# A change to a kernel

A Trainium2 kernel in raw Bass. Each change is traced through the code before it is run; then its result is given, and at the end why.

## The inputs

From the reference program:

~~~python
D_MODEL = 1024
BATCH = 1
SEQ = 512
DEPTH = 2
N_MIX_HEADS = 16
HEAD_DIM = D_MODEL // N_MIX_HEADS
N_HEADS_DIL = 6
DILATED_PAIRS = ((128, 1), (512, 4), (2048, 16))
N_HEADS_DIFF = 4
DIFF_QK_DIM = HEAD_DIM // 2
N_HEADS_SB = 6
D_MIX = (N_HEADS_DIL + N_HEADS_DIFF + N_HEADS_SB) * HEAD_DIM
IN_SIZES = (N_HEADS_DIL * HEAD_DIM,) * 3 + (N_HEADS_DIFF * 2 * DIFF_QK_DIM,) * 2 + (N_HEADS_DIFF * HEAD_DIM,) + (N_HEADS_SB * HEAD_DIM,) * 3
D_IN = sum(IN_SIZES)
D_FF = 2816
Q_BLOCK = 128
NORM_EPS = 1e-6
N_NORMS = 6
D_MIX_2 = D_MODEL
HG_WIDTH = D_MIX_2 // 2
HG_HEAD_DIM = 128
HG_HEADS = HG_WIDTH // HG_HEAD_DIM
HG_CHUNK = 64
NSA_WIDTH = D_MIX_2 - HG_WIDTH
NSA_HEAD_DIM = 64
NSA_HEADS = NSA_WIDTH // NSA_HEAD_DIM
NSA_KV_GROUPS = 2
NSA_HPG = NSA_HEADS // NSA_KV_GROUPS
CMP_BLOCK = 32
CMP_STRIDE = 16
CMP_HIDDEN = 128
SLC_BLOCK = 64
SLC_TOPK = 16
SLC_LOCAL = 2
WINDOW = 512
Q_BLOCK_2 = 64
N_BUCKETS = 32
MAX_DISTANCE = 128
ALPHA = (2.0 * DEPTH) ** 0.25
def setup_inputs(seed=0):
    out = dict(first_inputs(seed))
    for name, value in second_inputs(seed + 1).items():
        if name != "x":
            out[name + "_2"] = value
    return out
def setup_inputs(seed=0):
    import zlib
    import numpy as np
    out = dict(_drawn_inputs(seed))
    spreads = {}
    factors = {'diff_subln_gain': 3.321,
     'hg_lb_param_2': 4.544,
     'hg_norm_w_2': 8.0,
     'cmp_pos_k_2': 64.0,
     'cmp_pos_v_2': 47.011,
     'rel_bias_2': 8.0}
    for name, (base, spread) in spreads.items():
        noise = np.random.default_rng([zlib.crc32(name.encode()), seed]).standard_normal(out[name].shape)
        drawn = base * np.exp(spread * noise) if base else spread * noise
        out[name] = __import__('jax').numpy.asarray(drawn.astype(out[name].dtype))
    for name, factor in factors.items():
        out[name] = (out[name] * factor).astype(out[name].dtype)
    return out
~~~

## The kernel

This version passes the check below. Parts that the changes do not touch are left out, as marked.

~~~python
from contextlib import ExitStack
import math
import numpy as np
import concourse.bass as bass
from concourse import mybir
F32 = mybir.dt.float32
F32R = mybir.dt.float32r
BF16 = mybir.dt.bfloat16
ALU = mybir.AluOpType
ACT = mybir.ActivationFunctionType
AX_X = mybir.AxisListType.X
P = 128
S = 512
# ... lines 14 to 34 left out
NSA = 8
# ... lines 36 to 50 left out
def build(nc, t):
    ctx = ExitStack()
    with ctx:
        bank = [ctx.enter_context(nc.psum_tensor(f"bank{i}", [P, 512], F32)) for i in range(8)]
# ... lines 55 to 68 left out
        mats = at("mats", 26112, [P, 7, P])
# ... lines 70 to 135 left out
        o_taken = sem("o_taken")
        z_ready = sem("z_ready")
        z_abs = sem("z_abs")
# ... lines 139 to 151 left out
        early_out = sem("early_out")
# ... lines 153 to 212 left out
        onesD, blk64, negL, ident, negones = (mats[:, i, :] for i in (MEAN, HEAD_MEAN, NEG_FROM, IDENT, NEG1))
        def slot_sem(eng, n, i=0, per=0):
            eng.wait_ge(slot_in[n % NSLOT], i * (16 * per // NSLOT) + 16 * (n // NSLOT + 1))
        def landed(eng, n, i=0, per=0):
# ... lines 217 to 234 left out
        def product(eng, out, n, c0, c1, hi, lo, first, last, per=0):
# ... lines 236 to 239 left out
        def load(eng, n, src, width, i=0, per=0):
# ... lines 241 to 259 left out
        def hi(eng, n, width=WIDE, i=0, per=0):
# ... lines 261 to 270 left out
        def lo(eng, n, width=WIDE, i=0, per=0):
# ... lines 272 to 286 left out
        def add_squares(eng, r, m, i=0, per=0):
# ... lines 288 to 304 left out
        def pe_stat_out(eng, r, before, after, into):
            eng.wait_ge(sq_used, 8 * r + 7 + 2)
            eng.matmul(bank[6][:, :], onesD, acc, start=True, stop=False, skip_group_check=True)
            keep_warm(eng, before, into, S // 2)
            eng.wait_ge(sq_ready, 8 * r + 8)
            eng.matmul(bank[6][:, :], onesD, sq[:, 1, :], start=False, stop=True,
                       skip_group_check=True).then_inc(stat_ready, 1)
            keep_warm(eng, after, into)
        def pe_stat_in(eng, p, columns=False):
            eng.wait_ge(xsq_summed, p + 1)
            if columns:
                for tile in range(NT):
                    eng.matmul(bank[3][:, tile:tile + 1], acc[:, tile * P:(tile + 1) * P],
                               onesD[:, 0:1], start=True, stop=True, skip_group_check=True)
            eng.matmul(bank[6][:, :], onesD, acc, start=True, stop=True).then_inc(stat_ready, 1)
        def act_root(eng, q, eps, on=6):
            if on == 6:
                eng.wait_ge(stat_ready, q + 1)
            else:
                eng.wait_ge(sq_used, 8 * q + 8 + 2)
            eng.activation(lnv, bank[on][:, :], ACT.Ln, bias=eps).then_inc(ln_ready, 1)
            eng.wait_ge(ln_ready, q + 1)
            eng.activation(rs, lnv, ACT.Exp, scale=-0.5).then_inc(rs_ready, 1)
        def act_split(eng, xr, gains, fourth):
            for m in range(KD):
                if m == 4:
                    hi(eng, fourth)
                eng.wait_ge(x_ready, xr + m + 1)
                eng.activation(hH[:, m, :], xT[:, m, :], ACT.Copy, scale=gains[:, m:m + 1]).then_inc(h_hi, 1)
                eng.activation(yT[:, m, :], xT[:, m, :], ACT.Square).then_inc(xsq_ready, 1)
        def rest(eng, h0, m, gains):
            eng.wait_ge(h_hi, h0 + m + 1)
            if gains is None:
                eng.tensor_tensor(hL[:, m, :], xT[:, m, :], hH[:, m, :], ALU.subtract).then_inc(h_ready, 1)
            else:
                eng.scalar_tensor_tensor(hL[:, m, :], xT[:, m, :], gains[:, m:m + 1], hH[:, m, :],
                                         ALU.mult, ALU.subtract).then_inc(h_ready, 1)
        def scaled(eng, n, m, g):
            eng.scalar_tensor_tensor(yT[:, m, :], yT[:, m, :], g[:, m:m + 1], rs,
                                     ALU.mult, ALU.mult).then_inc(t_ready, 1)
        def moved(eng, n, m, b):
            eng.wait_ge(t_ready, n + m + 1)
            if b is None:
                eng.tensor_tensor(xT[:, m, :], xT[:, m, :], yT[:, m, :], ALU.add).then_inc(x_ready, 1)
            else:
                eng.tensor_scalar(xT[:, m, :], yT[:, m, :], b[:, m:m + 1], None, ALU.add).then_inc(x_ready, 1)
        def vector_lo(eng, n):
            eng.wait_ge(w_hi, n + 1)
            eng.wait_ge(w_lo, n)
            h, l = parts_of(n)
            eng.tensor_tensor(l, ring[:, n % NSLOT, :], h, ALU.subtract).then_inc(w_lo, 1)
        def dve_post(eng, q, n, g, third, h0=None, gains=None, b=None):
            vector_lo(eng, third)
            eng.wait_ge(rs_ready, q + 1)
            scaled(eng, n, 0, g)
            for m in range(KD + 1):
                if m < KD:
                    moved(eng, n, m, b)
                if m + 1 < KD:
                    scaled(eng, n, m + 1, g)
                if m >= 1 and h0 is not None:
                    rest(eng, h0, m - 1, gains)
            vector_lo(eng, third + 1)
        THIRD_BANKS = (4, 5)
        JOINT_BANKS = (0, 2, 1)
        def joint_of(eng, n, h0, banks):
            landed(eng, n + len(banks) - 1)
            for kc in range(KD):
                eng.wait_ge(h_hi, h0 + kc + 1)
                for u, b in enumerate(banks):
                    high, low = (v[:, kc * P:(kc + 1) * P] for v in parts_of(n + u))
                    eng.matmul(bank[b][:, :], high, hH[:, kc, :], start=(kc == 0), stop=False, skip_group_check=True)
                    eng.matmul(bank[b][:, :], low, hH[:, kc, :], start=False, stop=False, skip_group_check=True)
                eng.wait_ge(h_ready, h0 + kc + 1)
                for u, b in enumerate(banks):
                    mm = eng.matmul(bank[b][:, :], parts_of(n + u)[0][:, kc * P:(kc + 1) * P], hL[:, kc, :],
                                    start=False, stop=(kc == KD - 1), skip_group_check=True)
                    if kc == KD - 1:
                        mm.then_inc(slots_done, 1)
        def keep_warm(eng, times, into, columns=S):
            for _ in range(times):
                eng.matmul(bank[into][:, 0:columns], ident, mats[:, 0:columns // P, :], start=True, stop=True,
                           skip_group_check=True)
# ... lines 388 to 393 stand in the diff
                eng.wait_ge(sq_used, 8 * r + 9)
                if t:
                    eng.wait_ge(half_root, 1)
                eng.matmul(bank[6][:, at], onesD, acc[:, at], start=True, stop=False, skip_group_check=True)
                return
            if t:
                eng.wait_ge(sq_ready, 8 * r + 8)
            else:
                eng.wait_ge(half_sq, 1)
            eng.matmul(bank[6][:, at], onesD, sq[:, 1, at], start=False, stop=True,
                       skip_group_check=True).then_inc((half_stat, stat_ready)[t], 1)
        def pe_down_halves(eng, n, r, free):
            m = KD - 1
            free(eng, m)
            def part(s, t, between={}):
                at = HALVES[t]
                for b in range(DOWN[s]):
                    kc = sum(DOWN[0:s]) + b
                    if b in between:
                        between[b]()
                    mm = product(eng, bank[HALF_BANKS[t]][:, at], n + s, b * P, (b + 1) * P,
                                 guH[:, kc, at], guL[:, kc, at], kc == 0, kc == KF - 1)
                return mm
            landed(eng, n)
            part(0, 0)
            part(0, 1).then_inc(slots_done, 1)
            landed(eng, n + 1)
            part(1, 0)
            landed(eng, n + 2)
            part(2, 0, {5: lambda: pe_half_stat(eng, r, 0, False)}).then_inc(half_y, 1)
            part(1, 1, {2: lambda: pe_half_stat(eng, r, 0, True)}).then_inc(slots_done, 1)
            part(2, 1, {5: lambda: pe_half_stat(eng, r, 1, False)}).then_inc(slots_done, 1)
        def pe_enter_halves(eng, n, h0, banks, r):
            def piece(u, kc, t):
                at = HALVES[t]
                a, b = (v[:, kc * P:(kc + 1) * P] for v in parts_of(n + u))
                out, x, y = bank[banks[u]][:, at], hH[:, kc, at], hL[:, kc, at]
# ... lines 431 to 436 stand in the diff
                    if u == 0:
                        eng.wait_ge(half_hi, kc + 1)
                        eng.wait_ge(half_lo, kc + 1)
# ... lines 440 to 445 stand in the diff
                for u in range(3):
                    mm = piece(u, kc, 1 if kc < SPLIT else 2)
                    if kc == KD - 1:
                        mm.then_inc(slots_done, 1)
        def pe_ffn(eng, c, n0, h0, free, stat=None, norm=None, halves=None):
            def slot(i, k, u, per=0, banks=None):
                n = n0 + 2 * k + u
                landed(eng, n, i, 4)
                out = bank[k + 2 * u if banks is None else banks[u]]
                for kc in range(KD):
                    mm = product(eng, out[:, :], n, kc * P, (kc + 1) * P,
                                 hH[:, kc, :], hL[:, kc, :], kc == 0, kc == KD - 1, per)
                mm.then_inc(slots_done, 1)
            eng.wait_ge(g_free, KF * c + 2)
            if n0:
                joint_of(eng, n0, h0, JOINT_BANKS)
            slot(0, 1, 1)
            if stat is not None:
                pe_stat_in(eng, stat)
                for u in range(2):
                    slot(1, 0, u, 4, THIRD_BANKS)
                eng.wait_ge(g_scaled, KF * c + 2)
                eng.wait_ge(gsteps, 3 * KF * c + 2)
                for u in range(2):
                    slot(1, 1, u, 4)
            with eng.Fori(1 if stat is None else 2, KF // 2) as i:
                for k in range(2):
                    eng.wait_ge(g_free, i * 2 + (KF * c + k + 1))
                    for u in range(2):
                        slot(i, k, u, 4)
            n1 = n0 + 2 * KF
            def down(m, i=0, per=0, first=False):
                free(eng, m, i, per)
                kc = 0
                within = () if norm is None else pe_within(norm)
                for s, tiles_ in enumerate(DOWN):
                    n = n1 + 3 * m + s
                    landed(eng, n, i, 3 * per)
                    for b in range(tiles_):
                        if within and (m, kc) == (6, 6):
                            within[0](eng)
                        if within and (m, kc) == (7, KF - 2):
                            within[1](eng)
                        if first and kc in (0, KF - 2, KF - 1):
                            eng.wait_ge(g_free, KF * (c + 1) + 2 - (2, 1, 0)[(0, KF - 2, KF - 1).index(kc)])
                        mm = product(eng, bank[4 + m % 2][:, :], n, b * P, (b + 1) * P,
                                     guH[:, kc, :], guL[:, kc, :], kc == 0, kc == KF - 1)
                        kc += 1
                    mm.then_inc(slots_done, 1)
            down(0, first=True)
            down(1)
            with eng.Fori(0, 3 if norm is None and halves is None else 2) as i:
                down(2, i, 2)
                down(3, i, 2)
            if halves is not None:
                down(6)
                pe_down_halves(eng, n1 + 3 * (KD - 1), halves, free)
            if norm is not None:
                down(6)
                down(7)
        def rms_free(q):
            def wait(eng, m, i=0, per=0):
                if 8 * q + m >= 2:
                    eng.wait_ge(sq_ready, i * per + (8 * q + m - 1))
                    eng.wait_ge(y_done, i * per + (8 * q + m + 1))
            return wait
        def ln_free(q):
            def wait(eng, m, i=0, per=0):
                eng.wait_ge(y_done, i * per + (8 * q + m + 1))
            return wait
        def act_y(eng, r, n1, per_tile, m, i=0, per=0):
            eng.wait_ge(slots_done, i * (per * per_tile) + (n1 + per_tile * (m + 1)))
            eng.wait_ge(sq_used, i * per + (8 * r + m + 1))
            eng.activation(sq[:, m % 2, :], bank[4 + m % 2][:, :], ACT.Square).then_inc(sq_ready, 1)
        def dve_y(eng, r, m, i=0, per=0):
            add_squares(eng, r, m, i, per)
            dst = yT[:, m, :] if per == 0 else yT[:, bass.ds(i * per + m, 1), :].rearrange("p a s -> p (a s)")
            eng.tensor_copy(dst, bank[4 + m % 2][:, :]).then_inc(y_done, 1)
        def dve_ys(eng, r, halves=False):
# ... lines 525 to 573 left out
        def act_silu(eng, c, n0, stat=None):
# ... lines 575 to 653 left out
        def act_down(eng, n1, take, within=None, halves=False):
# ... lines 655 to 675 left out
        def act_ffn(eng, c, r, n0, q, halves=False):
# ... lines 677 to 735 left out
        def pe_proj_T(eng, n0, a, z, banks, h0=None, stat=None):
# ... lines 737 to 780 left out
        def pe_proj_N(eng, n0, banks, w=512, per=(2, 2, 2, 2), taken=None, after={}, between={}):
# ... lines 782 to 801 left out
        def dve_proj_N(eng, n0, banks, dst, w=512, slots=4, scale=None, order=range(NT)):
# ... lines 803 to 814 left out
        prob = [sc.take(S) for _ in range(4)]
# ... lines 816 to 842 left out
        def pe_soft(eng):
# ... lines 844 to 859 left out
            def turn(u):
# ... lines 861 to 863 left out
                for g in range(2):
# ... lines 865 to 867 left out
                    for j in range(i + 1):
                        mm = eng.transpose(bank[TURNED[g]][:, j * P:(j + 1) * P],
                                           prob[(first_map[u] + g) % PR][:, j * P:(j + 1) * P], ident)
                    mm.then_inc(p_turn, 1)
            def pv(pair):
                eng.wait_ge(p_back, 2 * NT * (pair + 1))
                if pair:
                    eng.wait_ge(o_taken, pair)
                for j in range(NT):
                    for g in range(2):
                        h = 2 * pair + g
                        mm = eng.matmul(bank[HEADS_OUT][g * DH:(g + 1) * DH, j * P:S],
                                        V1[:, j, h * DH:(h + 1) * DH], probT[:, g, j, j * P:S],
                                        start=(j == 0), stop=(j == NT - 1), skip_group_check=True)
# ... lines 882 to 905 left out
        def dve_soft(eng):
# ... lines 907 to 926 left out
            def take(pair):
                b = bank[HEADS_OUT][:, :]
                if pair < DIL // 2:
                    eng.wait_ge(o_hi, pair + 1)
                    eng.tensor_tensor(OUT_L[pair], b, OUT_H[pair], ALU.subtract).then_inc(o_taken, 1)
                else:
                    n = pair - DIL // 2
                    eng.wait_ge(d_rs, 2 * n + 2)
                    eng.scalar_tensor_tensor(dfull[:, n, :], b, subg, lnv, ALU.mult, ALU.mult).then_inc(o_taken, 1)
# ... lines 936 to 950 left out
                        if k >= PR:
                            eng.wait_ge(p_turn, 2 * (maps[k - PR][0] + 1))
                        eng.tensor_tensor_reduce(prob[k % PR][:, 0:w], bank[k % 4][:, 0:w],
                                                 tab1[:, 2 * pair + g, S - w:S], 1.0, 3.0e38, ALU.add, ALU.min,
                                                 stat[:, k % PR:k % PR + 1]).then_inc(p_max, 1)
                if 1 <= u <= len(units):
                    post(u - 1)
        def act_soft(eng):
            def back(u):
                pair, i = units[u]
                for g in range(2):
                    eng.wait_ge(p_turn, 2 * u + g + 1)
                    if pair and i == 0:
                        eng.wait_ge(o_ready, pair)
                    eng.activation(probT[:, g, 0:i + 1, i * P:(i + 1) * P],
                                   bank[TURNED[g]][:, 0:(i + 1) * P].rearrange("p (j s) -> p j s", j=i + 1),
                                   ACT.Copy).then_inc(p_back, 1)
            def take(pair):
                eng.wait_ge(o_ready, pair + 1)
                b = bank[HEADS_OUT][:, :]
                if pair < DIL // 2:
                    eng.activation(OUT_H[pair], b, ACT.Copy).then_inc(o_hi, 1)
                else:
                    if pair > DIL // 2:
                        eng.wait_ge(d_sum, pair - DIL // 2)
                    eng.activation(dsq, b, ACT.Square).then_inc(d_sq, 1)
            def root(n):
                eng.wait_ge(d_sum, n + 1)
                if n:
                    eng.wait_ge(o_taken, DIL // 2 + n)
                eng.activation(lnv, bank[3 + 3 * n][:, :], ACT.Ln, bias=EPS_RMS).then_inc(d_rs, 1)
                eng.wait_ge(d_rs, 2 * n + 1)
                eng.activation(lnv, lnv, ACT.Exp, scale=-0.5).then_inc(d_rs, 1)
            for u in range(len(units) + LAG + 1):
                if u < len(units):
                    w = (units[u][1] + 1) * P
                    for k in range(first_map[u], len(maps)):
                        if maps[k][0] != u:
                            break
                        eng.wait_ge(p_max, k + 1)
                        eng.activation(prob[k % PR][:, 0:w], prob[k % PR][:, 0:w], ACT.Exp, scale=-1.0,
                                       bias=stat[:, k % PR:k % PR + 1],
                                       accum_out=stat[:, 16 + k % PR:17 + k % PR]).then_inc(p_exp, 1)
                if LAG <= u < len(units) + LAG:
                    back(u - LAG)
                if late_done(u) is not None:
                    hi(eng, late_slot(late_done(u) + 2))
                if u - LAG >= NT and (u - LAG) % NT == 0:
                    take((u - LAG) // NT - 1)
                if u - LAG == NT * (DIL // 2 + 1) + 1:
                    root(0)
            root(1)
        def pool_diff(eng):
            for n in range(2):
                m = DIL // 2 + n
                eng.wait_ge(o_taken, m + 1)
                eng.tensor_copy(OUT_H[m], dfull[:, n, :]).then_inc(d_out, 1)
                eng.wait_ge(d_out, 2 * n + 1)
                eng.tensor_tensor(OUT_L[m], dfull[:, n, :], OUT_H[m], ALU.subtract).then_inc(d_out, 1)
        def zcols(a, c0, c1):
            return (c0 - 384, c1 - 384) if a == 3 else (c0, c1)
        Z_ORDER = (0, 1, 3, 2)
        def zb(h, a):
            return bank[3 * (h % 2) + [0, 1, 2, 1][a]]
        def z_pair(eng, pair, parts=(0, 1, 3, 2)):
            heads = (2 * pair, 2 * pair + 1)
            if pair:
                eng.wait_ge(z_w, 8 * pair)
            for a in parts:
                c0, c1 = zcols(a, a * P, S)
                for h in heads:
                    lo = (h % 2) * DH
                    eng.matmul(zb(h, a)[:, c0:c1], projT[lo:lo + DH, KC + pair, a * P:(a + 1) * P],
                               projT[lo:lo + DH, QC + pair, a * P:S], start=(a != 3), stop=False,
                               skip_group_check=True)
                for h in heads:
                    mm = eng.matmul(zb(h, a)[:, c0:c0 + P], matsb[:, 0, :], matsb[:, 1, :],
                                    start=False, stop=True, skip_group_check=True)
                    if a == 2:
# ... lines 1030 to 1035 stand in the diff
                        c0, c1 = zcols(a, b * P, S)
                        for part in (spH, spL):
                            mm = eng.matmul(zb(h, a)[:, c0:c1], negR[:, 0 if a == b else 1, :],
                                            part[:, h % 2, triangle(b):triangle(b) + (NT - b) * P],
                                            start=False, stop=True, skip_group_check=True)
                mm.then_inc(z_cum, 1)
            def pv(pair):
                eng.wait_ge(z_w, 8 * (pair + 1))
                eng.wait_ge(o_taken, 5 + pair)
                for a in range(NT):
                    for h in (2 * pair, 2 * pair + 1):
                        lo = (h % 2) * DH
                        mm = eng.matmul(bank[7][lo:lo + DH, a * P:S],
                                        V1[:, a, 640 + h * DH:640 + (h + 1) * DH],
                                        wts[:, h % 2, triangle(a):triangle(a) + (NT - a) * P],
                                        start=(a == 0), stop=(a == NT - 1), skip_group_check=True)
                        if a == NT - 1:
                            mm.then_inc(z_pv, 1)
            for pair in range(SB // 2):
                if pair:
                    z_pair(eng, pair)
                    pv(pair - 1)
                pe_early1(eng, 2 * pair)
                cum(2 * pair)
                pe_early1(eng, 2 * pair + 1, (0, 1))
                cum(2 * pair + 1)
                pe_early1(eng, 2 * pair + 1, (2, 3, 4))
            pv(SB // 2 - 1)
            for m in range(SB, KD):
                pe_early1(eng, m)
        def dve_stick(eng):
            def take(pair):
                eng.wait_ge(o_hi, DIL // 2 + pair + 1)
                eng.tensor_tensor(OUT_L[5 + pair], bank[7][:, :], OUT_H[5 + pair],
                                  ALU.subtract).then_inc(o_taken, 1)
            def softplus(h, a):
                c0, c1 = zcols(a, a * P, S)
                sp = softp[:, h % 2, triangle(a):triangle(a) + c1 - c0]
                eng.scalar_tensor_tensor(sp, zb(h, a)[:, c0:c1], 0.0, sp, ALU.max, ALU.add).then_inc(z_sp, 1)
            for h in range(SB):
                eng.wait_ge(z_ready, h + 1)
                eng.wait_ge(z_ln, h + 1)
                if h >= 2:
                    eng.wait_ge(z_cum, h - 1)
                softplus(h, Z_ORDER[0])
                for n, b in enumerate(Z_ORDER):
                    if n + 1 < NT:
                        softplus(h, Z_ORDER[n + 1])
                    sp, high, low = (v[:, h % 2, triangle(b):triangle(b) + (NT - b) * P] for v in (softp, spH, spL))
                    eng.wait_ge(z_sp, 4 * h + n + 1)
                    eng.tensor_copy(high, sp).then_inc(z_parts, 1)
                    eng.wait_ge(z_parts, 8 * h + 2 * n + 1)
                    eng.tensor_tensor(low, sp, high, ALU.subtract).then_inc(z_parts, 1)
                if h >= 2 and h % 2:
                    take(h // 2 - 1)
            take(2)
        def act_stick(eng):
            def first(h):
                eng.wait_ge(z_ready, h + 1)
                if h:
                    eng.wait_ge(z_ln, h)
                for a in range(NT):
                    c0, c1 = zcols(a, a * P, S)
                    t0 = triangle(a)
                    eng.activation(absz[:, t0:t0 + c1 - c0], zb(h, a)[:, c0:c1], ACT.Abs).then_inc(z_abs, 1)
                eng.wait_ge(z_abs, 4 * (h + 1))
                eng.activation(absz, absz, ACT.Exp, scale=-1.0).then_inc(z_exp, 1)
                eng.wait_ge(z_exp, h + 1)
                if h >= 2:
                    eng.wait_ge(z_parts, 8 * (h - 1))
                eng.activation(softp[:, h % 2, :], absz, ACT.Ln, bias=1.0).then_inc(z_ln, 1)
            def weights(h):
                eng.wait_ge(z_cum, h + 1)
                if h >= 2:
                    eng.wait_ge(z_pv, h - 1)
                for a in range(NT):
                    c0, c1 = zcols(a, a * P, S)
                    t0 = triangle(a)
                    eng.activation(wts[:, h % 2, t0:t0 + c1 - c0], zb(h, a)[:, c0:c1], ACT.Exp).then_inc(z_w, 1)
# ... lines 1115 to 1136 left out
        def pe_tile(eng, out, n0, per, m, made, parts_h, parts_l, qs=None):
# ... lines 1138 to 1150 left out
        A1_MADE = [(o_taken, 3), None, None, (d_out, 2), (d_out, 4)]
        B1_MADE = [(o_taken, 6), (o_taken, 7), (o_taken, 8)]
        def pe_early1(eng, m, qs=None):
            if m:
                eng.wait_ge(early_out, m)
# ... lines 1156 to 1158 left out
        def act_early1(eng, m):
            eng.wait_ge(*tile_end(n_out, A1, m, 0))
            eng.activation(early[:, m, :], bank[6][:, :], ACT.Copy).then_inc(early_out, 1)
# ... lines 1162 to 1168 left out
        def act_out1(eng):
            for m in range(KD):
# ... lines 1171 to 1174 left out
                if m in (1, 3, 5, 7):
                    hi(eng, n_out + A1 + 2 + (1, 3, 5, 7).index(m))
        def dve_out1(eng):
# ... lines 1178 to 1184 left out
            eng.wait_ge(early_out, KD)
# ... lines 1186 to 1206 left out
        def start_layer(block):
            names = sorted(nsem, key=lambda name: nsem[name].num)
            cuts = [0] + [names.index([n for n in names if n in found][k]) for k in (3, 6, 9)] + [len(names)]
# ... lines 1210 to 1220 left out
            def _(sp):
                clear(sp, 0)
            @block.scalar
            def _(act):
                clear(act, 1)
            @block.vector
            def _(dve):
                clear(dve, 2)
            @block.gpsimd
            def _(pool):
                clear(pool, 3)
        onehot, rb, rows8 = mix[0:33, 0:640], mix[0:33, 640:648], mix[0:8, 648:1288]
        def bias_table(first, count, step):
            return bass.AP(tensor=t["spread"].tensor, offset=first * 640 + P - 1,
                           ap=[[NSA * 640 - 1, P], [step * 640, count], [1, S]])
# ... lines 1236 to 1238 left out
        def pe_first(eng):
            def high(n, kc, v, first=False):
                return eng.matmul(bank[JOINT_BANKS[n]][:, :], parts_of(n)[0][:, kc * P:(kc + 1) * P], v[:, kc, :],
                                  start=first, stop=False, skip_group_check=True)
            def low(n, kc):
                return eng.matmul(bank[JOINT_BANKS[n]][:, :], parts_of(n)[1][:, kc * P:(kc + 1) * P], hH[:, kc, :],
                                  start=False, stop=(kc == KD - 1), skip_group_check=True)
# ... lines 1246 to 1269 left out
        with nc.Block() as block:
            @block.sync
            def _(sp):
# ... lines 1273 to 1277 left out
                sp.dma_start(mats[:, :, :], t["mats"]).then_inc(par_in, 16)
# ... lines 1279 to 1283 left out
                sp.dma_start(t["spread"], t["row"].unsqueeze(0).broadcast_to([P, NSA, 640])).then_inc(bias_out, 16)
                slot_sem(sp, 4)
            @block.tensor
            def _(pe):
                pe_first(pe)
            @block.scalar
            def _(act):
# ... lines 1291 to 1304 left out
            def _(dve):
# ... lines 1306 to 1314 left out
                dve.tensor_copy(matsb[:, 0, :], ident)
                dve.tensor_copy(matsb[:, 1, :], mats[:, MASK, :])
# ... lines 1317 to 1319 left out
            def _(pool):
# ... lines 1321 to 1343 left out
        for layer in range(DEPTH):
            with nc.Block() as block:
                @block.sync
                def _(sp):
# ... lines 1348 to 1362 left out
                def _(pe):
# ... lines 1364 to 1376 left out
                def _(act):
# ... lines 1378 to 1397 left out
                def _(dve):
# ... lines 1399 to 1437 left out
                def _(pool):
# ... lines 1439 to 1452 left out
        tab2 = mix[:, forget_at:forget_at + NSA * S].rearrange("p (h s) -> p h s", h=NSA)
# ... lines 1454 to 1565 left out
        def pe_compress(eng):
# ... lines 1567 to 1569 left out
            for kind, (w1, src) in enumerate(((w1k, winK), (w1v, winV))):
                for i in range(16):
                    mm = eng.matmul(bank[0][:, kind * 64:kind * 64 + 2 * NCMP], w1[:, i, :], src[:, i, :],
                                    start=(i == 0), stop=(i == 15), skip_group_check=True)
            mm.then_inc(c_hid, 1)
        def pe_compress_out(eng):
            eng.wait_ge(c_act, 1)
            for g in range(2):
                eng.matmul(bank[6][g * DH:(g + 1) * DH, 0:NCMP], w2k, chid[:, 0, g * NCMP:(g + 1) * NCMP],
                           start=True, stop=True, skip_group_check=True)
            for r in range(4):
                g = r % 2
                mm = eng.matmul(bank[7][32 * r:32 * r + NCMP, 0:DH], chid[:, 1, g * NCMP:(g + 1) * NCMP], w2v,
                                start=True, stop=True, skip_group_check=True)
# ... lines 1584 to 1608 left out
        def pe_turn(eng, j, kcs=range(KD)):
# ... lines 1610 to 1619 left out
        def pe_hgrn_turn(eng):
            eng.wait_ge(f_act, 8)
            for h in range(HG):
                for b in range(NT):
                    mm = eng.transpose(bank[K_BANKS[h]][:, b * P:(b + 1) * P], kN[:, b, h * P:(h + 1) * P], ident)
                mm.then_inc(k_turn, 1)
        def pe_hgrn_suffix(eng):
# ... lines 1627 to 1630 left out
            for b in range(3):
                eng.matmul(bank[SUF_BANKS[b]][:, :], mats[:, AFTER, :], LF[:, b, :],
# ... lines 1633 to 1677 left out
        def pe_hgrn(eng):
# ... lines 1679 to 1681 left out
            def scores(u):
# ... lines 1683 to 1687 left out
                for l in range(LEVELS):
# ... lines 1689 to 1695 left out
                    for k, q, w in tiles:
                        eng.matmul(out[k:k + QUART, at + q:at + q + w], KL[:, u % 2, l, k:k + QUART],
                                   QR[:, u % 2, l, q:q + w], start=True, stop=True, skip_group_check=True)
                for k in range(0, P, QUART):
                    mm = eng.matmul(bank[3][k:k + QUART, 3 * P + k:3 * P + k + QUART],
                                    kT[:, h, b * P + k:b * P + k + QUART],
                                    projT[:, HQ + h, b * P + k:b * P + k + QUART], start=True, stop=True,
                                    skip_group_check=True)
# ... lines 1704 to 1721 left out
            def output(u):
# ... lines 1723 to 1729 left out
                mm = eng.matmul(o, HV[:, b, h * P:(h + 1) * P], scs[:, u % 2, :], start=True,
                                stop=(b == 0), skip_group_check=True)
                if b:
                    n = 3 * h + b - 1
                    eng.wait_ge(st_ready, n + 1)
                    mm = eng.matmul(o, ST[:, n % 4, :], QI[:, u % 4, :], start=False, stop=True,
                                    skip_group_check=True)
# ... lines 1737 to 1833 left out
                            eng.wait_ge(u_ready, n + 1)
                            if n >= 4:
                                eng.wait_ge(ho_ready, (n - 4) // 3 * NT + (n - 4) % 3 + 2)
                            if b == 0:
                                eng.tensor_copy(ST[:, n % 4, :], bank[7][:, 0:P]).then_inc(st_ready, 1)
                            else:
                                eng.wait_ge(st_ready, n)
                                eng.scalar_tensor_tensor(ST[:, n % 4, :], ST[:, (n - 1) % 4, :],
                                                         E[:, u % 2, 1023:1024], bank[7][:, 0:P],
                                                         ALU.mult, ALU.add).then_inc(st_ready, 1)
                if u >= 8 and u % NT == 0:
                    dve_head_out(eng, u // NT - 2)
        def pool_hgrn(eng):
            def gated(h, part):
                full = projT[:, HGT + h, :]
                if part == 0:
                    eng.wait_ge(hout, h + 1)
                    eng.wait_ge(silu_g, 4)
                    eng.tensor_tensor(full, tmp[:, h % 2, :], full, ALU.mult).then_inc(hmix, 1)
                elif part == 1:
                    eng.wait_ge(hmix, 3 * h + 1)
                    eng.tensor_copy(guH[:, HQ + h, :], full).then_inc(hmix, 1)
                else:
                    eng.wait_ge(hmix, 3 * h + 2)
                    eng.tensor_tensor(guH[:, HGT + h, :], full, guH[:, HQ + h, :], ALU.subtract).then_inc(hmix, 1)
            eng.wait_ge(k_back, 4)
            for u in range(HU + 1):
                if late2_done(u) is not None:
                    n = n_in2 + T2_SLOT[T2_EARLY + late2_done(u)] + 2
                    lo(eng, n, width(n))
                if u >= 9 and (u - 9) % NT < 3:
                    gated((u - 9) // NT, (u - 9) % NT)
            for u in range(HU + 1, HU + 8):
                if (u - 9) % NT < 3:
                    gated((u - 9) // NT, (u - 9) % NT)
        sc.at = both_at
        pslot = [sc.take(4 * S).rearrange("p (w g s) -> p w g s", w=2, g=2) for _ in range(2)]
        pslot.append(mix[:, span_at:span_at + 4 * S].rearrange("p (w g s) -> p w g s", w=2, g=2))
        probS = sc.take(4096)
        probC = projT[:, KCM:KCM + 2, :]
        pslot_c = sc.take(4 * P).rearrange("p (r m n) -> p r m n", r=2, m=2)
        st3 = sc.take(64)
        least, sums, recip = ([st3[:, 6 * (3 * k + r):6 * (3 * k + r) + 6] for r in range(3)] for k in range(3))
        pT = [probS.rearrange("p (w j s) -> p w j s", w=2, j=NT), yflat.rearrange("p (w j s) -> p w j s", w=2, j=NT)]
        NU = 4 * NT
        CMP, SLC, WIN = range(3)
        MADE = ((CMP, 0), (SLC, 1), (CMP, 1), (SLC, 0), (WIN, 1), (WIN, 0))
        READ = ((SLC, 1), (CMP, 0), (CMP, 1), (SLC, 0), (WIN, 1), (WIN, 0))
        WRITTEN = (2, 3, 3, 4, 5, 6)
        FREED = (3, 1, 3, 4, 5, 6)
        def cw(i):
            return 8 * i + 7
        def cmp_slot(u, g):
            hp, i = divmod(u, NT)
            at = 64 * (i % 2) + 32 * g
            return pslot_c[:, hp % 2, i // 2, at:at + cw(i)]
        def score_bank(w, g, m):
            if w == CMP:
                return bank[4][:, 64 * g:64 * g + m]
            return bank[2 * (w - 1) + g][:, 0:m]
        def pe_nsa(eng):
            eng.wait_ge(tp_free, 13)
            eng.wait_ge(dec_exp, 2 * HU)
            eng.wait_ge(a_mask, A_MASKS * HU)
            eng.wait_ge(hout, HG - 1)
            def scores(u):
                hp, i = divmod(u, NT)
                n = (i + 1) * P
                if i == 0:
                    eng.wait_ge(tp_free, 13 + hp)
                for o, (w, g) in enumerate(MADE):
                    lo = g * DH
                    keys = (kcmp[lo:lo + DH, 0:cw(i)], projT[lo:lo + DH, KSL, 0:n], projT[lo:lo + DH, KWI, 0:n])[w]
                    if u:
                        eng.wait_ge(p_max, 6 * (u - 1) + FREED[o])
                    if w == CMP and g == 1:
                        eng.wait_ge(s_ready, 6 * u + 1)
                    eng.matmul(score_bank(w, g, cw(i) if w == CMP else n), projT[lo:lo + DH, NQ + hp, i * P:(i + 1) * P],
                               keys, start=True, stop=True).then_inc(s_ready, 1)
# ... lines 1913 to 1918 stand in the diff
                        eng.wait_ge(p_back, 4 * (u - 1) + (2 * g + 2 if (u - 1) % NT < 2 else g + 3))
                    if i >= 2 and w == WIN:
                        eng.wait_ge(p_back, 4 * u + g + 1)
                    for j in range(i + 1):
                        mm = eng.transpose(bank[5 + g][:, (at + j) * P:(at + j + 1) * P],
                                           pslot[u % 3][:, w - 1, g, j * P:(j + 1) * P], ident)
                    mm.then_inc(p_turn, 1)
            def turn_cmp(hp):
                eng.wait_ge(c_norm, 4 * hp + 4)
                for m in range(2):
                    mm = eng.transpose(bank[4][:, (2 + m) * P:(3 + m) * P], pslot_c[:, hp % 2, m, :], ident)
                mm.then_inc(c_turn, 1)
            def pv(hp):
                eng.wait_ge(p_back, 16 * (hp + 1))
                eng.wait_ge(c_back, hp + 1)
                eng.wait_ge(early_out, EARLY_BEFORE[hp])
                o = bank[7]
                for w in range(2):
                    for j in range(NT):
                        for g in range(2):
                            lo = g * DH
                            eng.matmul(o[lo:lo + DH, j * P:S], vg[:, j, w * P + lo:w * P + lo + DH],
                                       pT[g][:, w, j, j * P:S], start=(w == 0 and j == 0), stop=False,
                                       skip_group_check=True)
                for i in (0, 2, 1, 3):
                    if i == 1:
                        mm.then_inc(c_half, 1)
                        eng.wait_ge(c_half, hp + 1)
                    for g in range(2):
                        lo, row = g * DH, 64 * (i % 2) + 32 * g
                        mm = eng.matmul(o[lo:lo + DH, i * P:(i + 1) * P], vcmp[row:row + cw(i), 0:DH],
                                        probC[row:row + cw(i), hp % 2, i // 2 * P:(i // 2 + 1) * P], start=False,
                                        stop=(i == NT - 1), skip_group_check=True)
                mm.then_inc(o_ready, 1)
            scores(0)
            pe_hgrn_last(eng)
            scores(1)
            pe_early2(eng, 0, (0, 1, 2))
            eng.wait_ge(hout, HG)
            for u in range(NU):
                if u + 2 < NU:
                    scores(u + 2)
                if u % NT == NT - 1:
                    turn_cmp(u // NT)
                turn(u, SLC)
                if u % NT < 2:
                    turn(u, WIN)
                if u and u % NT == 0:
                    pv(u // NT - 1)
                if u == 0:
                    pe_early2(eng, 0, (3,))
                if u == 1:
                    eng.wait_ge(early_out, 1)
                    eng.matmul(bank[7][:, :], onesD, early2(0), start=True, stop=True).then_inc(mean_out, 1)
                if u in EARLY2_AT:
                    pe_early2(eng, EARLY2_AT.index(u) + 1)
                if u % NT >= 2:
                    turn(u, WIN)
            pv(NSA // 2 - 1)
        EARLY2_AT = (2, 6, 7, 10, 11, 14, 15)
        guess = sq[:, 1, :]
        EARLY_BEFORE = [1 + sum(u < 4 * (hp + 1) for u in EARLY2_AT) for hp in range(NSA // 2)]
        A2 = B2 = 4
        A2_MADE = [(hmix, 3 * h + 3) for h in range(HG)]
        B2_MADE = [(o_taken, 1 + hp) for hp in range(NSA // 2)]
        def early2(m):
            return early[:, m, :] if m < 4 else early_more[:, m - 4, :]
        def pe_early2(eng, m, qs=None):
            if m == 1:
                eng.wait_ge(mean_kept, 1)
            elif m:
                eng.wait_ge(early_out, m)
            elif qs[0] == 0:
                eng.wait_ge(hrs, 2 * HG - 1)
            for k, hp in enumerate(range(3)):
                if m == 1 + sum(u < 4 * (hp + 1) for u in EARLY2_AT):
                    eng.wait_ge(o_taken, hp + 1)
            pe_tile(eng, bank[7][:, :], n_out2, A2, m, A2_MADE, [guH[:, HQ + h, :] for h in range(HG)],
                    [guH[:, HGT + h, :] for h in range(HG)], qs)
        def dve_early2(eng, m):
            eng.wait_ge(*tile_end(n_out2, A2, m, 0))
            eng.scalar_tensor_tensor(early2(m), xT[:, m, :], ALPHA, bank[7][:, :],
                                     ALU.mult, ALU.add).then_inc(early_out, 1)
        def dve_early2_mid(eng, m):
# ... lines 2003 to 2005 left out
            eng.wait_ge(early_out, m + 1)
# ... lines 2007 to 2044 left out
        def dve_nsa(eng):
# ... lines 2046 to 2049 left out
            def post(u):
# ... lines 2051 to 2063 left out
                for w in (SLC, WIN):
# ... lines 2065 to 2073 left out
            def take(hp):
                eng.wait_ge(o_hi, hp + 1)
                eng.tensor_tensor(hL[:, HG + hp, :], bank[7][:, :], hH[:, HG + hp, :], ALU.subtract).then_inc(o_taken, 1)
            for u in range(NU + 2):
                if u < NU:
# ... lines 2079 to 2098 left out
                if u == NU + 1:
                    back_cmp(NSA // 2 - 1)
                if u == 0:
                    dve_head_out(eng, HG - 1)
                if u - 2 in EARLY2_AT:
                    dve_early2(eng, EARLY2_AT.index(u - 2) + 1)
                if 1 <= u <= NU:
# ... lines 2106 to 2108 left out
                if u - 2 in EARLY2_AT:
                    dve_early2_mid(eng, EARLY2_AT.index(u - 2) + 1)
                if u >= 6 and (u - 2) % NT == 0:
                    take((u - 2) // NT - 1)
            take(NSA // 2 - 1)
        def act_nsa(eng):
# ... lines 2115 to 2134 left out
            for u in range(NU + 2):
                if u < NU:
# ... lines 2137 to 2148 left out
                if 1 <= u <= NU:
                    back(u - 1)
                if u in (4, 9, 13):
                    hi(eng, n_out2 + 2 + (4, 9, 13).index(u))
        def dve_sum(eng, q, n1, per_tile, m, i=0, per=0):
# ... lines 2154 to 2163 left out
        def add_output(eng, m, i=0, per=0):
# ... lines 2165 to 2171 left out
        def pe_within(q):
            def shift(eng):
                eng.wait_ge(acc_steps, OUT_SUMS + SHIFT)
                eng.matmul(bank[6][:, :], onesD, acc, start=True, stop=True,
                           skip_group_check=True).then_inc(shift_ready, 1)
            def sums(eng):
# ... lines 2178 to 2181 left out
                eng.matmul(bank[6][:, :], onesD, acc if q == 0 else yT[:, KD - 2, :], start=True, stop=False,
                           skip_group_check=True)
                eng.wait_ge(c_sum, 7 * q + 7)
                eng.matmul(bank[7][:, :], onesD, sqsum, start=True, stop=False, skip_group_check=True)
            return shift, sums
        def pe_layer_norm(eng, q, joint=True):
            if joint:
                keep_warm(eng, 1, 3, S // 2)
            eng.wait_ge(y_done, 8 * q + 8 + 2)
            eng.matmul(bank[6][:, :], onesD, yT[:, KD - 1, :], start=False, stop=True,
                       skip_group_check=True).then_inc(e_ready, 1)
            eng.wait_ge(c_sq, 8 * q + 8)
            eng.matmul(bank[7][:, :], onesD, sq[:, 0, :], start=False, stop=True,
                       skip_group_check=True).then_inc(v_ready, 1)
            if joint:
                keep_warm(eng, 4, 3)
# ... lines 2198 to 2236 left out
        def dve_ln(eng, q, g, last=False):
# ... lines 2238 to 2262 left out
        def act_square(eng, q, m):
            if q == 0:
                eng.wait_ge(y_done, m + 3)
            else:
                eng.wait_ge(c_ready, CENTERED.index(m) + 1)
# ... lines 2268 to 2272 left out
        def act_ln(eng, q, b, third, last=False):
# ... lines 2274 to 2302 left out
        for layer in range(DEPTH):
# ... lines 2304 to 2306 left out
            with nc.Block() as block:
                @block.sync
                def _(sp):
# ... lines 2310 to 2340 left out
                def _(pe):
# ... lines 2342 to 2366 left out
                def _(act):
# ... lines 2368 to 2414 left out
                def _(dve):
# ... lines 2416 to 2450 left out
                def _(pool):
# ... lines 2452 to 2467 left out
def constants():
# ... lines 2469 to 2477 left out
    mats = np.zeros((7, P, P), np.float32)
    mats[0] = -1.0
    mats[1] = 1.0 / D
    mats[2] = (j // DH == k // DH) / DH
    mats[3] = -1.0 * (j >= k)
    mats[4] = np.eye(P)
    mats[5] = j > k
    mats[6] = np.where(j >= k, -BIG, 0.0)
    return table1, np.ascontiguousarray(mats.transpose(1, 0, 2))
# ... lines 2487 to 2509 left out
def laid_out(x, norm_gains, w_ffn_gate, w_ffn_up, w_ffn_down, w_in, w_out, diff_lambda, diff_subln_gain, **second):
    a = {}
    a["xT"] = x[0].T.reshape(KD, P, S).transpose(1, 0, 2)
    a["table1"], a["mats"] = constants()
# ... lines 2514 to 2563 left out
def laid_out_2(a, w_in_2, hg_lb_param_2, hg_norm_w_2, cmp_pos_k_2, cmp_w1_k_2, cmp_w2_k_2, cmp_pos_v_2,
# ... lines 2565 to 2567 left out
    a["bias_rows"] = np.concatenate([onehot, np.concatenate([rel_bias_2, np.ones((1, NSA), np.float32)])], 1)
# ... lines 2569 to 2593 left out
def kernel(**inputs):
# ... lines 2595 to 2600 left out
    t["spread"] = nc.dram_tensor("spread", (P, NSA, 640), F32).ap()
    t["row"] = nc.dram_tensor("row", (NSA, 640), F32).ap()
# ... lines 2603 to 2607 left out
~~~

## The check

Each version is built for the chip and then run in the instruction-level simulator with its race detector on. The run must end, and the outputs must be finite and agree with the reference within bounds. A version can fail by a data race, a semaphore race, a deadlock, NaN or inf, wrong values, a read of memory that it has not written, or a refusal by the build. The simulator fills memory that was never written with NaN and refuses most reads of bytes that still belong to an earlier tile. The race detector takes semaphore waits and drains, with what follows from them, as order. Queue order serves between TensorE's matmuls and transposes, except in the row-tile case below; on another engine it does not order a compute instruction's write after an earlier compute instruction's read, whatever the distance. It also counts as data races, when nothing orders them, two engines on one PSUM bank and 32-partition quadrant, reads included; two matmuls from different row tiles of one tiling mode into one bank and quadrant; and two Pool instructions in which different Q7 cores both read or both write the same 16 partitions, the cores being counted from each operand's start partition. A wait on an engine's compute instruction covers its earlier compute instructions. Most reads of SBUF or PSUM bytes last written under another tensor's name are refused, padding included.

## Change 1, to the kernel above

~~~diff
--- before.py
+++ after.py
@@ -388,6 +388,7 @@
         HALVES = (slice(0, S // 2), slice(S // 2, S), slice(0, S))
         SPLIT = 3
         HALF_BANKS = (5, 3)
+        WARM_BANK = 7
         def pe_half_stat(eng, r, t, squared):
             at = HALVES[t]
             if not squared:
@@ -431,6 +432,7 @@
                 eng.matmul(out, a, x, start=(kc == 0 and t == 0), stop=False, skip_group_check=True)
                 eng.matmul(out, a, y, start=False, stop=False, skip_group_check=True)
                 return eng.matmul(out, b, x, start=False, stop=(kc == KD - 1), skip_group_check=True)
+            keep_warm(eng, 3, WARM_BANK, S // 2)
             for u in range(3):
                 landed(eng, n + u)
                 for kc in range(SPLIT):
@@ -440,6 +442,7 @@
                     piece(u, kc, 0)
                     if (u, kc) == (0, 1):
                         pe_half_stat(eng, r, 1, True)
+            keep_warm(eng, 4, WARM_BANK, S // 2)
             for kc in range(KD):
                 eng.wait_ge(h_hi, h0 + kc + 1)
                 eng.wait_ge(h_ready, h0 + kc + 1)
@@ -1030,6 +1033,9 @@
                         mm.then_inc(z_ready, 1)
         def pe_stick(eng):
             def cum(h):
+                if h == 0:
+                    eng.wait_ge(o_taken, 5)
+                    keep_warm(eng, 3, 7)
                 for n, b in enumerate(Z_ORDER):
                     eng.wait_ge(z_parts, 8 * h + 2 * n + 2)
                     for a in range(b + 1):
@@ -1913,6 +1919,10 @@
             def turn(u, w):
                 i = u % NT
                 at = 2 * (w - 1) if i < 2 else 0
+                if u == NU - 2 and w == SLC:
+                    eng.wait_ge(o_taken, NSA // 2 - 1)
+                    eng.wait_ge(early_out, EARLY2_AT.index(u) + 1)
+                    keep_warm(eng, 3, 7)
                 for g in range(2):
                     eng.wait_ge(p_norm, 4 * u + 2 * (w - 1) + g + 1)
                     if u and w == SLC:
~~~

### Trace

1. The hunks in order.
 - `WARM_BANK = 7` is a new Python name.
 - In `pe_enter_halves`, three `keep_warm` matmuls of 256 columns go into bank 7 before the first pieces.
 - Four more of the same go between the SPLIT pieces and the KD loop.
 - In `cum`, at h == 0, there is a wait for `o_taken` 5, then three 512-column matmuls into bank 7.
 - In `turn`, at u == 14 with SLC, there are waits for `o_taken` 3 and `early_out` 6, then three 512-column matmuls into bank 7.
 No semaphore gains an increment.

2. Operands. `keep_warm` multiplies `ident` by `mats[:, 0:columns // P, :]`. For 256 columns that is 2 blocks of 128, and for 512 it is 4 of the 7 blocks. The output is `bank[into][:, 0:columns]`, at most 512 fp32, which is one 2 KiB bank, the Trainium skill's limit for one matmul. `mats` is loaded by `sp.dma_start(mats[:, :, :], t["mats"])`, and the same helper already runs with both widths. The operands are legal and written.

3. Does hunk 2 or 3 destroy a live accumulation? A start=True matmul clears the bits of its whole bank on the 32-partition quadrants that it writes. The pieces at SPLIT = 3 leave partial sums open in `bank[banks[u]]` while the four warm matmuls run. `HALF_BANKS` holds 5 and 3, `down` uses 4 and 5, and the statistic is in bank 6. Gate and up products use `bank[k + 2 * u]`, banks 0 to 3, and the third pair 4 and 5. The caller's `banks` for `pe_enter_halves` is left out; the printed triple of the same role is `JOINT_BANKS = (0, 2, 1)`. No printed line puts a piece in bank 7.

4. Is another engine reading bank 7 at that time? Readers of bank 7 include the softmax, stick-breaking and NSA takes, the HGRN state update, the early tiles, and layer-norm statistics. None belongs to the FFN and its entry. `act_root(..., on)` can read a bank other than 6, but its callers are left out. The later mixer matmul writes to bank 7 are on the same PE queue, where matmuls complete in program order. No conflict follows from printed lines.

5. Hunk 4, first trip. Pair 0 runs `pe_early1(eng, 0)`, then `cum(0)`. DIL // 2 is 3, with two differential pairs, so `dve_soft` takes 5 pairs and its last take raises `o_taken` to 5. That take waits for `d_rs` 4, which ACT posts after its Square of the same bank and both roots, so both engines' reads are behind the wait. `pv(0)` itself waits `o_taken` 5 + 0 before writing bank 7.

6. Could the earlier wait deadlock? `A1_MADE` ends with `(d_out, 4)`, and the Pool posts that only after `o_taken` 5. The early tile in front of `cum(0)` therefore leans on the same event, although the body of `pe_tile` is left out. The five takes depend on `pe_soft` and not on `cum`, so the count is reachable. For h = 1 to 5 the branch is skipped.

7. Between this warm-up and `pv(0)`, `zb` uses banks 0 to 5 and the early tile bank 6. `pv(0)` begins with start=True at a == 0 over `0:S`, on both 64-partition halves, so no identity product survives.

8. Hunk 5: NU = 16, so u = 14, and `EARLY2_AT.index(14)` is 5, giving `early_out` 6. Bank 7's users before that point are `pe_early2(5)` at u = 11 and `pv(2)` at u = 12. The DVE evacuates tile 5 at its u = 13 (13 - 2 = 11), the sixth increment. `take(2)` runs at DVE u = 14 and raises `o_taken` to 3; it waits `o_hi` 3, so ACT's read is covered too.

9. Is there a cycle at u = 14? DVE iteration 14 handles scores(14), issued by PE at u = 12, and `post(13)`, whose turns PE passed at u = 13. `p_norm` for unit 14 can come only from `post(14)`, in iteration 15, if that helper makes it; its lines are partly left out. The turn already waited on that later point. Afterwards `pe_early2(6)` waits `early_out` 6 and `o_taken` 3, the same two counts (1 + 5 = 6 for hp = 2). Neither needs turn(14), and nothing writes bank 7 in between.

10. Row tiles: `pv` uses short-row `vcmp` matmuls in bank 7, whereas the warm matmuls use all 128 rows. The `o_taken` 3 wait comes after that group's `o_ready`, so the two are ordered. `pe_early2(6)` next follows with full-row operands.

11. Weighing: the riskiest access is bank 7 in `pe_enter_halves`, which has no wait; the bank assignments leave it idle, subject to unseen callers. The u = 14 writes are closed by `eng.wait_ge(o_taken, NSA // 2 - 1)` and the `early_out` wait. The forecast is a pass.

Verdict before the run: it passes the check (chance of passing: 82 in 100).

### Result

The version passed the check. It also gave the right result on a Trainium2 chip.

## Why change 1 passed

A near version failed with a data race:

~~~text
PsumBankConflict: PSUM bank conflict (core 0): PE WRITE(bank2) and the earlier Activation READ(bank2) both use PSUM bank 2, partitions 0-31, and nothing orders them: the earlier instruction is Activation instruction #284 and engine PE is only synchronized with Activation instructions through #281.
Prior Instruction I-4173 : ACT Activation out=[dt.float32@mix_73_set+20416:[[25552, 128], [1, 256]]] in=[dt.float32@bank2_set+256:[[512, 128], [1, 256]], 0, 1, 0] func=ActivationFunctionType.Abs  update:S[z_abs]++1
[cut]
~~~

From that version to this one:

~~~diff
--- before.py
+++ after.py
@@ -1035,5 +1035,6 @@
             def cum(h):
                 if h == 0:
-                    keep_warm(eng, 6, 2, S // 2)
+                    eng.wait_ge(o_taken, 5)
+                    keep_warm(eng, 3, 7)
                 for n, b in enumerate(Z_ORDER):
                     eng.wait_ge(z_parts, 8 * h + 2 * n + 2)
@@ -1919,9 +1920,9 @@
                 i = u % NT
                 at = 2 * (w - 1) if i < 2 else 0
+                if u == NU - 2 and w == SLC:
+                    eng.wait_ge(o_taken, NSA // 2 - 1)
+                    eng.wait_ge(early_out, EARLY2_AT.index(u) + 1)
+                    keep_warm(eng, 3, 7)
                 for g in range(2):
-                    if u == NU - 2 and w == WIN and g == 0:
-                        for _ in range(12):
-                            eng.matmul(bank[4][:, P:2 * P], ident, mats[:, 0, :], start=True, stop=True,
-                                       skip_group_check=True)
                     eng.wait_ge(p_norm, 4 * u + 2 * (w - 1) + g + 1)
                     if u and w == SLC:
~~~

The easiest place to break is the warm-up in `cum(0)`, because ACT and DVE are working through PSUM there. `zb(h, a)` covers banks 0 to 5 and `act_early1` reads bank 6. Bank 7 belongs to `pv(0)`, which itself waits `o_taken` 5. The added `eng.wait_ge(o_taken, 5)` puts the same wait before the warm writes, and `pv(0)` later overwrites them with start=True over `0:S` on both 64-partition halves.

The near version wrote bank 2 instead, with `keep_warm(eng, 6, 2, S // 2)` ahead of the loop's `z_parts` waits. For head 0, `zb(0, 2)` is bank 2 with columns 256 to 512, exactly the `Abs` read named in the message. PE was synchronized with ACT only through #281, and the read is #284. The columns are disjoint (0 to 256 against 256 to 512), but the message's rule, and the Trainium skill's on PSUM collisions, goes by bank and quadrant. Moving to bank 7 removes the pair; the wait orders the new writes after the takes.

By the skill, start=True there would also clear the bits of bank 2's open sums, so the later start=False products would overwrite; not run.

The trace in hindsight. Step 4's "None belongs to the FFN and its entry" is too broad: `pe_ffn` with `norm` calls `pe_within`, whose `sums` writes the layer-norm statistics to bank 7, and the lines that read them are left out; its conclusion stood. Steps 5 to 7 decided the `cum` site: five takes (3 dilated pairs and 2 differential), `d_rs` 4 before the last, and a fresh start in `pv(0)`. Step 3 rested on the left-out `banks` argument of `pe_enter_halves`, step 4 on left-out `act_root` callers, step 6 on the left-out body of `pe_tile`, step 9 partly on unseen `post` lines, and the full-row operands in step 10 on `pe_tile` again. The pass settles for the simulator that these hide no conflict or deadlock; the chip run separately gave the right result. Step 11 ranked `pe_enter_halves` as riskiest, while the near run failed in `cum`.

To carry over. When dummy matmuls are added to keep TensorE busy, list who last reads or writes the chosen PSUM bank on ScalarE and VectorE, by bank and quadrant rather than by columns, and find the wait before the first dummy write and the start=True write that follows it.
